# A layer with feed-forward blocks around an S5 and mLSTM mixer

A Trainium2 kernel in Tile, and a series of changes to it. Each change is traced through the code, then its result is given.

The SP queue streams weight blocks from HBM in program order. For each block from `fetch` the Scalar engine rounds a high part into `whi`, the Vector engine forms the remainder in `wlo`, and TensorE accumulates three products in PSUM (high by high, high by low, low by high). `weights` fetches a few blocks ahead of the matmuls that use them, and `after` hooks and the `bg` list place transposes, gate work and S5 steps between those matmuls. In the mixer, `s5` runs a complex recurrence through `drive`, `scan`, `unrotate` and `emit`, while `gates`, `scores` and `heads` build the mLSTM output. Semaphores are generated from each tile's reads and writes, and a tile waits for a slot of its tag before its first write; the printed PSUM pools have four `accb` and four `tpb` banks.

## The inputs

The reference program's inputs, by name, type and shape:

~~~text
x: float32 [1, 256, 2048]
ffn1_norm: float32 [1, 2048]
ffn1_w1: float32 [1, 2048, 5632]
ffn1_w3: float32 [1, 2048, 5632]
ffn1_w2: float32 [1, 5632, 2048]
mix_norm: float32 [1, 2048]
w_in: float32 [1, 2048, 4104]
conv_w: float32 [1, 4, 1024]
conv_b: float32 [1, 1024]
b_i: float32 [1, 4]
b_f: float32 [1, 4]
mlstm_norm: float32 [1, 1024]
lam_re: float32 [1, 64, 64]
lam_im: float32 [1, 64, 64]
log_dt: float32 [1, 64]
b_re: float32 [1, 64, 64, 16]
b_im: float32 [1, 64, 64, 16]
c_re: float32 [1, 64, 16, 64]
c_im: float32 [1, 64, 16, 64]
d_skip: float32 [1, 64, 16]
w_glu: float32 [1, 1024, 1024]
b_glu: float32 [1, 1024]
w_out: float32 [1, 2048, 2048]
ffn2_norm: float32 [1, 2048]
ffn2_w1: float32 [1, 2048, 5632]
ffn2_w3: float32 [1, 2048, 5632]
ffn2_w2: float32 [1, 5632, 2048]
final_norm: float32 [2048]
~~~

## The kernel

This version passes the check below. Parts that the changes do not touch are left out, as marked.

~~~python
from contextlib import ExitStack
import concourse.bass as bass
import concourse.tile as tile
from concourse import mybir
from concourse._compat import with_exitstack
from concourse.masks import make_identity
F32 = mybir.dt.float32
F32R = mybir.dt.float32r
AF = mybir.ActivationFunctionType
ALU = mybir.AluOpType
AX = mybir.AxisListType
PSUM = bass.MemoryType.PSUM
DRAM = bass.MemoryType.DRAM
P = 128
S = 256
TT = S // P
D = 2048
DFF = 5632
KD = D // P
NC = 512
KK = 2
FCH = DFF // NC
HALVES = (6, 5)
H = 4
DV = 256
L = 64
NCK = S // L
QK0, V0, O0, U0 = 0, 1024, 2048, 3080
GATE0 = 3072
GW = 36
NPAIR = 32
NJ = 8
HC = S // 2
EPS = 1e-6
S5_RATE = 0.69
AHEAD = 2
WIDE = 1088
WARM = 8
MORE_WARM = 4
MAGIC = 12582912.0
LOG2E = 1.4426950408889634
LN2_HI, LN2_LO = 0.693359375, -2.12194440054690583e-4
INV2PI = 0.15915494309189535
TWO_PI = 6.283185307179586476925286766559
def _two_pi_parts():
    import math
    parts, rest = [], TWO_PI
    for bits in (8, 8, 8):
        e = math.floor(math.log2(abs(rest)))
        step = 2.0 ** (e - bits + 1)
        part = math.trunc(rest / step) * step
        parts.append(part)
        rest -= part
    parts.append(rest + 2.4492935982947064e-16)
    return parts
class _Layer:
    def __init__(self, ctx, tc, a, out):
        self.ctx, self.tc, self.nc, self.a, self.out = ctx, tc, tc.nc, a, out
        self.hooks = []
        self.bg = []
        self.rate = 1
        self.credit = 0
        self.steps = self.plan()
        self.ahead = []
    def pool(self, name, bufs=1, space=None, ctx=None):
        kw = {"space": space} if space is not None else {}
        if space is None:
            kw["reuse_waits"] = "tile"
        return (ctx or self.ctx).enter_context(self.tc.tile_pool(name=name, bufs=bufs, **kw))
    def after(self, steps, fn):
        self.hooks.append([steps, fn])
    def tick(self):
# ... lines 73 to 84 left out
    def drain_bg(self):
        while self.bg:
            self.bg.pop(0)()
    def bank(self):
        return self.tp.tile([P, 512], F32, name="tpb")
    def pair(self):
        return [self.acc.tile([P, 512], F32, name="accb") for _ in range(TT)]
    def plan(self):
        steps = []
        def add(name, ks, c0, n=NC):
            steps.extend((name, k, KK, c0, n) for k in ks[::KK])
        def ffn(l):
            c0 = 0
            for n in HALVES:
                for c in range(c0, c0 + n):
                    add(f"ffn{l}_w1", range(KD), c * NC)
                    add(f"ffn{l}_w3", range(KD), c * NC)
                for o in range(3 if l == 2 and c0 else 4):
                    add(f"ffn{l}_w2", range(4 * c0, 4 * (c0 + n)), o * NC)
                c0 += n
# ... lines 105 to 122 left out
        return steps
    def weights(self, name, k, kk, c0, n):
        while self.steps and len(self.ahead) <= AHEAD:
            step = self.steps.pop(0)
            self.ahead.append((step, self.fetch(*step)))
        step, w = self.ahead.pop(0)
        assert step == (name, k, kk, c0, n), (step, name, k, kk, c0, n)
        return w
    def fetch(self, name, k, kk, c0, n):
        nc = self.nc
        view = self.wview(name)
        raw = self.wraw.tile([P, KK * NC], F32, name="wraw")[:, :kk * n]
        nc.sync.dma_start(out=raw.rearrange("p (k n) -> p k n", n=n), in_=view[:, k:k + kk, c0:c0 + n])
        hi = self.whi.tile([P, KK * NC], F32R, name="whi")[:, :kk * n]
        nc.scalar.copy(hi, raw)
        lo = self.wlo.tile([P, KK * NC], F32R, name="wlo")[:, :kk * n]
        nc.vector.tensor_sub(lo, raw, hi.bitcast(F32))
        return hi.rearrange("p (k n) -> p k n", n=n), lo.rearrange("p (k n) -> p k n", n=n)
    def step_tok(self, acc, xs, part, w, n, first, last):
# ... lines 142 to 152 left out
        for t, x, wt in todo:
            left.pop(0)
            nc.tensor.matmul(acc[t][:, :n], lhsT=x, rhs=wt, start=first and t not in seen,
                             stop=last and t not in left)
            seen.add(t)
    def gemm_tok(self, acc, xs, view, ks, c0, n, first=True, last=True):
        for i in range(0, len(ks), KK):
            part = ks[i:i + KK]
            w = self.weights(view, part[0][1], len(part), c0, n)
            self.step_tok(acc, xs, part, w, n, first and i == 0, last and i + KK >= len(ks))
            self.tick()
    def start(self, acc, view, gain):
        W = lambda i: self.weights(view, i * KK, KK, 0, NC)
        M = lambda i, w: self.step_tok(acc, self.xs, [(i * KK, 0), (i * KK + 1, 0)], w, NC, i == 0, i == 7)
        T = lambda c, halves=(0, 1): self.transpose_x(c, gain, halves)
        ET = mybir.EngineType
        with self.tc.manual_schedule(engines={ET.PE, ET.Activation, ET.DVE}):
            self.load_x(0)
            T(0, (0,))
            self.ahead.append((self.steps[0], self.fetch(*self.steps.pop(0))))
            T(0, (1,))
            self.warm(MORE_WARM)
            self.ahead.append((self.steps[0], self.fetch(*self.steps.pop(0))))
            self.load_x(1)
            for i in range(8):
                M(i, W(i))
                if i % 2 == 0 and i < 6:
                    T(i // 2 + 1)
                if i % 2 == 0 and i < 4:
                    self.load_x(i // 2 + 2)
                if i >= 4:
                    self.sumsq(i - 4)
        self.finish_rstd()
    def gemm_ch(self, acc, xs, view, nk, c0):
        nc = self.nc
        for k0 in range(0, nk, KK):
            wh, wl = self.weights(view, k0, KK, c0, NC)
            kw = dict(skip_group_check=True)
            o = lambda nt: acc[nt // 2][:, (nt % 2) * S:(nt % 2 + 1) * S]
            ns = lambda nt: slice(nt * P, (nt + 1) * P)
            for kk in range(KK):
                xh, xl = xs(k0 + kk)
                for nt in range(4):
                    st = k0 + kk == 0 and nt % 2 == 0
                    nc.tensor.matmul(o(nt), lhsT=wh[:, kk, ns(nt)], rhs=xh, start=st, stop=False, **kw)
                    nc.tensor.matmul(o(nt), lhsT=wh[:, kk, ns(nt)], rhs=xl, start=False, stop=False, **kw)
            for kk in range(KK):
                xh, xl = xs(k0 + kk)
                sp = k0 + kk == nk - 1
                for nt in range(4):
                    nc.tensor.matmul(o(nt), lhsT=wl[:, kk, ns(nt)], rhs=xh, start=False, stop=sp, **kw)
            self.tick()
    def wview(self, name):
        return self.a[name][0].rearrange("(k p) n -> p k n", p=P)
    def setup(self):
        nc = self.nc
        self.const = self.pool("const")
        self.xp = self.pool("xp")
        self.xTp = self.pool("xTp")
        self.wraw = self.pool("wrawp", 4)
        self.whi = self.pool("whip", 3)
        self.wlo = self.pool("wlop", 3)
        self.small = self.pool("small", 2)
        self.junkp = self.pool("junkp", 1)
        self.s5p = self.pool("s5p", 2)
        self.dram = self.ctx.enter_context(self.tc.tile_pool(name="s5dram", bufs=1, space=DRAM))
        self.acc = self.ctx.enter_context(self.tc.tile_pool(name="acc", bufs=4, space=PSUM))
        self.tp = self.ctx.enter_context(self.tc.tile_pool(name="tp", bufs=4, space=PSUM))
        c = self.const
        self.x = [self.xp.tile([P, TT, NC], F32, name=f"x{i}") for i in range(4)]
        xin = self.a["x"][0].rearrange("(t p) n -> p t n", p=P)
        vec0 = self.s5p.tile([KD, P], F32, name="vec0", tag="s5k0")
        nc.sync.dma_start(out=vec0, in_=self.a["ffn1_norm"][0].rearrange("(k p) -> k p", p=P))
        self.load_x = lambda i, a=0, b=NC: nc.sync.dma_start(out=self.x[i][:, :, a:b],
                                                             in_=xin[:, :, i * NC + a:i * NC + b])
        idle = self.junkp.tile([P, NC + 112], F32, name="junk")[:, :NC]
        nc.vector.memset(idle, 0.0)
        self.idle = idle.bitcast(mybir.dt.bfloat16)[:, :NC]
        self.warm(WARM)
        self.ident = c.tile([P, P], F32, name="ident")
        make_identity(nc, self.ident)
        self.ones = c.tile([P, P], F32, name="ones")
        nc.vector.memset(self.ones, 1.0)
        nc.scalar.activation(self.ones[:, 0:1], self.ones[:, 0:1], AF.Square)
        self.mhalf = c.tile([P, 72], F32, name="mhalf")[:, :8]
        nc.vector.memset(self.mhalf, -0.5)
        self.cols0 = c.tile([P, KD], F32, name="cols0")
# ... lines 240 to 243 left out
        vecs = self.s5p.tile([rows, P], F32, name="vecs", tag="s5k0")
# ... lines 245 to 258 left out
        self.cols = c.tile([P, rows], F32, name="cols")
        def late():
            b = self.bank()
            nc.tensor.transpose(b[:, :rows], vecs, self.ident[:rows, :rows])
            nc.vector.tensor_copy(self.cols, b[:, :rows])
            w = where["b_glu"]
            nc.vector.tensor_scalar(self.cols[:, w:w + 8], self.cols[:, w:w + 8], 0.5, None, op0=ALU.mult)
            w = where["mlstm_norm"]
            nc.vector.tensor_scalar(self.cols[:, w:w + 8], self.cols[:, w:w + 8], 0.5, None, op0=ALU.mult)
        self.after(6, late)
        self.col = lambda name, i: self.cols[:, where[name] + i:where[name] + i + 1]
        self.gcol = c.tile([GW, 1], F32, name="gcol")
# ... lines 271 to 273 left out
        self.wgr = c.tile([P, KD, 2 * H], F32, name="wgr")
    def warm(self, n):
        b = self.bank()
        for i in range(n):
            self.tc.keep_in_program_order(self.nc.tensor.matmul(
                b, lhsT=self.idle[:, :P], rhs=self.idle, start=True, stop=True))
    def new_xT(self):
        self.xh = [None] * 4
        self.xl = [None] * 4
        self.ss = self.small.tile([P, TT, 5], F32, name="ss")
    def square(self, dst, src):
        junk = self.junkp.tile([P, NC], F32, name="junk")[:, :src.shape[-1]]
        return self.nc.scalar.activation(junk, src, AF.Square, accum_out=dst)
    def sumsq(self, c):
        for t in range(TT):
            self.square(self.ss[:, t, c:c + 1], self.x[c][:, t, :])
    def transpose_x(self, c, gain, halves=(0, 1)):
        nc = self.nc
        if halves[0] == 0:
            self.xh[c] = self.xTp.tile([P, 4, S], F32R, name=f"xh{c}")
            self.xl[c] = self.xTp.tile([P, 4, S], F32R, name=f"xl{c}")
        xh, xl = self.xh[c], self.xl[c]
        for half in halves:
            b = self.bank()
            for i in range(2):
                kt = half * 2 + i
                for t in range(TT):
                    o = i * S + t * P
                    nc.tensor.transpose(b[:, o:o + P], self.x[c][:, t, kt * P:(kt + 1) * P], self.ident)
            for i in range(2):
                kt = half * 2 + i
                g = gain(c * 4 + kt)
                src = b[:, i * S:(i + 1) * S]
                nc.scalar.activation(xh[:, kt, :], src, AF.Copy, scale=g)
            for i in range(2):
                kt = half * 2 + i
                g = gain(c * 4 + kt)
                src = b[:, i * S:(i + 1) * S]
                nc.vector.scalar_tensor_tensor(xl[:, kt, :], src, g, xh[:, kt, :].bitcast(F32),
                                               op0=ALU.mult, op1=ALU.subtract)
    def xs(self, k):
        return self.xh[k // 4][:, k % 4, :], self.xl[k // 4][:, k % 4, :]
    def finish_rstd(self):
        nc = self.nc
        tot = self.small.tile([P, TT], F32, name="tot")
        nc.vector.tensor_reduce(tot, self.ss[:, :, 0:4], op=ALU.add, axis=AX.X)
        ms = self.small.tile([P, TT], F32, name="ms")
        nc.vector.tensor_scalar(ms, tot, 1.0 / D, EPS, op0=ALU.mult, op1=ALU.add)
        rstd = self.small.tile([P, TT], F32, name="rstd")
        nc.gpsimd.tensor_tensor(rstd, ms, self.mhalf[:, :TT], op=ALU.pow)
        self.rstd = rstd
    def ffn(self, l, chunk_done):
        nc = self.nc
        w1, w3, w2 = (f"ffn{l}_{n}" for n in ("w1", "w3", "w2"))
        with ExitStack() as ctx:
# ... lines 329 to 332 left out
            for hi_, n in enumerate(HALVES):
                gs = []
                self.rate = self.ffn1_rate if l == 1 else 1
                for c in range(n):
# ... lines 337 to 344 left out
                    for t in range(TT):
                        s.append(fp.tile([P, NC], F32, name=f"s{t}"))
# ... lines 347 to 352 left out
                    gh = gp.tile([P, 4, S], F32R, name="gh")
                    gl = gp.tile([P, 4, S], F32R, name="gl")
# ... lines 355 to 370 left out
    def tail(self, w2, gs, c0):
        nc = self.nc
        V = nc.vector
# ... lines 374 to 376 left out
        for half in range(2):
            col = c * NC + half * W
            ws = []
            for i, k0 in enumerate(range(0, n, 4)):
                raw = self.wraw.tile([P, KK * NC], F32, name="wraw")
                nc.sync.dma_start(out=raw.rearrange("p (k n) -> p k n", n=W),
                                  in_=self.wview(w2)[:, c0 * 4 + k0:c0 * 4 + k0 + 4, col:col + W])
                if half and i < 4:
                    hi = self.xTp.tile([P, 4, S], F32R, name=f"xh{i}").rearrange("p k n -> p (k n)")
                    lo = self.xTp.tile([P, 4, S], F32R, name=f"xl{i}").rearrange("p k n -> p (k n)")
                else:
                    hi = self.whi.tile([P, KK * NC], F32R, name="whi")
                    lo = self.wlo.tile([P, KK * NC], F32R, name="wlo")
# ... lines 390 to 403 left out
        for t in range(TT):
# ... lines 405 to 409 left out
            tot = self.small.tile([P, 1], F32, name=f"ftot{t}")
            V.tensor_reduce(tot, self.ss[:, t, :], op=ALU.add, axis=AX.X)
            V.tensor_scalar(tot, tot, 1.0 / D, EPS, op0=ALU.mult, op1=ALU.add)
            r = self.small.tile([P, 1], F32, name=f"frstd{t}")
# ... lines 414 to 449 left out
    def ffn_ctx(self, l, ctx):
        if l == 1:
            self.s5_params(ctx)
        else:
            nc = self.nc
            fn = self.pool("fnp", ctx=ctx).tile([P, D], F32, name="fn")
            nc.scalar.dma_start(out=fn, in_=self.a["final_norm"].partition_broadcast(P))
            self.fn = fn
    def s5_params(self, ctx):
# ... lines 459 to 461 left out
        V, G = nc.vector, nc.gpsimd
        n = [0]
        def T(w=NPAIR, dt=F32):
            n[0] += 1
            return sp.tile([P, w], dt, name=f"sp{n[0]}")
        lamrow = sp.tile([NPAIR, 2, P], F32, name="lamrow")
        ldrow = sp.tile([1, 64], F32, name="ldrow")
        braw = [sp.tile([P, NPAIR, 16], F32, name=f"braw{i}") for i in range(2)]
        craw = [sp.tile([P, NJ, 64], F32, name=f"craw{i}") for i in range(2)]
        tasks = self.bg
        def load(**kw):
            tasks.append(lambda: nc.gpsimd.dma_start(**kw))
# ... lines 474 to 486 left out
        maskh = sp.tile([P, 2], F32, name="maskh")
        maskg = sp.tile([P, 2], F32, name="maskg")
        maskq = sp.tile([P, 4], F32, name="maskq")
# ... lines 490 to 523 left out
        def f_dt():
            exp_parts(ld, em1, s1, s2)
            V.scalar_tensor_tensor(dt_, em1, 1.0, s1.bitcast(F32), op0=ALU.add, op1=ALU.mult)
            V.tensor_tensor(dt_, dt_, s2.bitcast(F32), op=ALU.mult)
        tasks.append(f_dt)
        s1b, s2b, em1b = T(dt=I32), T(dt=I32), T()
        def f_ea():
            V.tensor_tensor(ar, lr, dt_, op=ALU.mult)
            exp_parts(ar, em1b, s1b, s2b)
            V.tensor_tensor(sc, s1b.bitcast(F32), s2b.bitcast(F32), op=ALU.mult)
            V.scalar_tensor_tensor(ea, em1b, 1.0, s1b.bitcast(F32), op0=ALU.add, op1=ALU.mult)
            V.tensor_tensor(ea, ea, s2b.bitcast(F32), op=ALU.mult)
            V.tensor_tensor(eam1, em1b, sc, op=ALU.mult)
            V.scalar_tensor_tensor(eam1, sc, -1.0, eam1, op0=ALU.add, op1=ALU.add)
        tasks.append(f_ea)
        NA = 8 * NPAIR
# ... lines 540 to 542 left out
        def f_ang():
            V.tensor_tensor(av[:, 0, :], li, dt_, op=ALU.mult)
            for m in range(1, 8):
                V.tensor_scalar(av[:, m, :], av[:, 0, :], float(2 ** m), None, op0=ALU.mult)
            V.tensor_scalar(nn, ang, INV2PI, MAGIC, op0=ALU.mult, op1=ALU.add)
            V.tensor_scalar(nn, nn, MAGIC, None, op0=ALU.subtract)
            for part in _two_pi_parts():
                V.scalar_tensor_tensor(ang, nn, -part, ang, op0=ALU.mult, op1=ALU.add)
            V.tensor_scalar(ang, ang, 0.5, None, op0=ALU.mult)
            V.tensor_tensor(h2, ang, ang, op=ALU.mult)
        tasks.append(f_ang)
        def f_sin():
            cs, f = [], 1.0
            for i in range(1, 7):
                f *= -(2 * i) * (2 * i + 1)
                cs.append(1.0 / f)
            cs = cs[::-1]
            V.tensor_scalar(sh, h2, cs[0], None, op0=ALU.mult)
            for cf in cs[1:]:
                V.scalar_tensor_tensor(sh, sh, cf, h2, op0=ALU.add, op1=ALU.mult)
            V.scalar_tensor_tensor(sh, sh, 1.0, ang, op0=ALU.add, op1=ALU.mult)
# ... lines 564 to 582 left out
        self.R = self.const.tile([P, NPAIR], F32, name="R")
# ... lines 584 to 602 left out
        bb = [[sp.tile([P, NPAIR, 16], F32, name=f"bb{ta}{ri}") for ri in range(2)] for ta in range(2)]
        tb = sp.tile([P, NPAIR, 16], F32, name="tb")
        def cmul(dst, x, yr, yi):
            yr_, yi_ = (y.unsqueeze(2).broadcast_to([P, NPAIR, 16]) for y in (yr, yi))
            V.tensor_tensor(dst[0], x[0], yr_, op=ALU.mult)
            V.tensor_tensor(tb, x[1], yi_, op=ALU.mult)
            V.tensor_tensor(dst[0], dst[0], tb, op=ALU.subtract)
            V.tensor_tensor(dst[1], x[0], yi_, op=ALU.mult)
            V.tensor_tensor(tb, x[1], yr_, op=ALU.mult)
            V.tensor_tensor(dst[1], dst[1], tb, op=ALU.add)
        tasks.append(lambda: cmul(bb[1], braw, fr, fi))
        tasks.append(lambda: cmul(bb[0], bb[1], lbr, lbi))
        self.spill = [[self.dram.tile([P, w], F32, name=f"spill{nm}{j}") for nm, w in
                       (("rot", 1024), ("w1", 512), ("w2", 512), ("k0", 128))] for j in range(NJ)]
        def per_j(j):
# ... lines 618 to 620 left out
            tr = [st.tile([P, 4, 64], F32, name=f"tr{i}") for i in range(2)]
# ... lines 622 to 632 left out
            stg = [st.tile([P, 4, 2, 2, 16], F32, name=f"stg{ri}") for ri in range(2)]
            def stage_b():
                mh = maskh.unsqueeze(1).unsqueeze(3).broadcast_to([P, 4, 2, 16])
                for ri in range(2):
                    for ta in range(2):
                        src = bb[ta][ri][:, ii, :].unsqueeze(2).broadcast_to([P, 4, 2, 16])
                        V.tensor_tensor(stg[ri][:, :, ta], src, mh, op=ALU.mult)
            stc = [st.tile([P, 2, 64], F32, name=f"stc{ri}") for ri in range(2)]
            def stage_c():
                for ri in range(2):
                    src = craw[ri][:, j, :].unsqueeze(1).broadcast_to([P, 2, 64])
                    self.tc.keep_in_program_order(V.tensor_tensor(
                        stc[ri], src, maskg.unsqueeze(2).broadcast_to([P, 2, 64]), op=ALU.mult))
# ... lines 646 to 658 left out
            tw = [st.tile([P, 4, 32], F32, name=f"tw{i}") for i in range(2)]
            def clam():
                w = w2.rearrange("p (a q r) -> p a q r", a=4, q=4)
                lr_, li_ = (v[:, ii].unsqueeze(2).broadcast_to([P, 4, 32]) for v in (lbr, lbi))
                V.tensor_tensor(tw[0], w[:, 0], lr_, op=ALU.mult)
                V.tensor_tensor(tw[1], w[:, 1], li_, op=ALU.mult)
                V.tensor_tensor(w[:, 2], tw[0], tw[1], op=ALU.add)
                V.tensor_tensor(tw[0], w[:, 1], lr_, op=ALU.mult)
                V.tensor_tensor(tw[1], w[:, 0], li_, op=ALU.mult)
                V.tensor_tensor(w[:, 3], tw[0], tw[1], op=ALU.subtract)
            def kzero():
# ... lines 670 to 676 left out
                V.tensor_tensor(k0.rearrange("p (q r) -> p q r", q=4),
                                b[:, 0:32].unsqueeze(1).broadcast_to([P, 4, 32]),
                                maskq.unsqueeze(2).broadcast_to([P, 4, 32]), op=ALU.mult)
            def spill():
                for t, d in zip((rot, w1, w2, k0), self.spill[j]):
                    nc.gpsimd.dma_start(out=d, in_=t)
# ... lines 683 to 688 left out
    def s5_tiles(self, skip=None):
        return [self.s5p.tile([P, w], F32, name=f"s5{nm}") if i != skip else None for i, (nm, w) in
                enumerate((("rot", 1024), ("w1", 512), ("w2", 512), ("k0", 128)))]
    def mixer(self, chunk_done):
        nc = self.nc
        V, G, A = nc.vector, nc.gpsimd, nc.scalar
        self.drain_bg()
        self.rate = 1
        with ExitStack() as ctx:
            ma = self.pool("mixa", ctx=ctx)
            mp = self.pool("mix", ctx=ctx)
            tp2 = self.pool("mix2", 2, ctx=ctx)
            win, wglu, wout = "w_in", "w_glu", "w_out"
            ks = [(k, k) for k in range(KD)]
            rstd = lambda t: self.rstd[:, t:t + 1]
            rB = mp.tile([P, S], F32, name="rB")
            hrstd = mp.tile([P, TT], F32, name="hrstd")
            def make_rB():
                b = self.bank()
                for t in range(TT):
                    dg = tp2.tile([P, S], F32, name="dg", tag="th")[:, :P]
                    V.tensor_scalar(dg, self.ident, rstd(t), None, op0=ALU.mult)
                    nc.tensor.matmul(b[:, t * P:(t + 1) * P], lhsT=self.ones, rhs=dg, start=True, stop=True)
                V.tensor_copy(rB, b[:, :S])
                V.tensor_scalar(hrstd, self.rstd, 0.5, None, op0=ALU.mult)
            self.after(7, make_rB)
            uT = [ma.tile([P, 4, 2, HC], F32, name=f"uT{i}", tag=f"uT{i}") for i in range(2)]
            u4 = [ma.tile([P, 8, HC], F32, name=f"u4{i}", tag=f"u4{i}") for i in range(2)]
            def evac_u(hf, acc):
                for b in range(2):
                    V.tensor_tensor(uT[hf][:, 2 * b:2 * b + 2].rearrange("p j t c -> p j c t"),
                                    acc[b].rearrange("p (j c t) -> p j c t", j=2, t=2),
                                    rB.rearrange("p (c t) -> p c t", t=2).unsqueeze(1).broadcast_to([P, 2, HC, 2]),
                                    op=ALU.mult)
                v4 = u4[hf].rearrange("p (j e) c -> p j e c", e=2)
                for q in range(4):
                    for ta in range(2):
                        r = (q % 2) * 64 + ta * 32
                        nc.gpsimd.dma_start(out=v4[r:r + 32, :, q // 2, :],
                                            in_=uT[hf][q * 32:(q + 1) * 32, :, ta, :])
            yT = ma.tile([P, NJ, S], F32, name="yT")
            yh = ma.tile([P, NJ, S], F32R, name="yh")
            yl = ma.tile([P, NJ, S], F32R, name="yl")
            Ss = [mp.tile([P, 4, HC + 1], F32, name=f"S{i}") for i in range(2)]
            for i in range(2):
                G.memset(Ss[i][:, :, 0:1], 0.0)
            Rt = [mp.tile([P, 4, HC], F32, name=f"Rt{i}") for i in range(2)]
            for i in range(2):
                G.memset(Rt[i][:, :, 0:1], 0.0)
            def s5(j):
                hf, jj = j // 4, j % 4
                env = {}
                def load():
                    rot, w1, w2, k0 = self.s5_tiles()
                    for t, d in zip((rot, w1, w2, k0), self.spill[j]):
                        nc.sync.dma_start(out=t, in_=d)
                    rv = rot.rearrange("p (a q c) -> p a q c", a=2, q=4)
                    At = [mp.tile([P, 2, 4, HC], F32, name=f"A{i}") for i in range(2)]
                    self.tc.keep_in_program_order(A.copy(
                        Rt[j % 2][:, :, 1:], self.R[:, 4 * j:4 * j + 4].unsqueeze(2).broadcast_to([P, 4, HC - 1])))
                    env["t"] = rv, w1, w2, k0, At
                def drive():
                    rv, w1, w2, k0, At = env["t"]
                    bs = [self.bank() for d in range(2)]
                    for b4 in range(4):
                        for d in range(2):
                            ds = slice(d * 64, (d + 1) * 64)
                            nc.tensor.matmul(bs[d][:, b4 * P:(b4 + 1) * P], lhsT=w1[ds, b4 * P:(b4 + 1) * P],
                                             rhs=u4[hf][ds, 2 * jj + b4 % 2, :], start=True, stop=True,
                                             tile_position=(d * 64, 0))
                    for d in range(2):
                        for ri in range(2):
                            x = bs[d][:, ri * S:(ri + 1) * S].rearrange("p (q c) -> p q c", q=2)
                            V.tensor_tensor(At[ri][:, :, d::2, :], x.unsqueeze(1).broadcast_to([P, 2, 2, HC]),
                                            rv[:, :, d::2, :], op=ALU.mult)
                    G.tensor_tensor(At[0][:, 0], At[0][:, 0], At[1][:, 1], op=ALU.add)
                    G.tensor_tensor(At[1][:, 0], At[1][:, 0], At[0][:, 1], op=ALU.subtract)
                def scan():
                    rv, w1, w2, k0, At = env["t"]
                    for a in range(2):
                        x = At[a][:, 0].rearrange("p q c -> p (q c)")
                        V.tensor_tensor_scan(x, Rt[j % 2].rearrange("p q c -> p (q c)"), x, 0.0,
                                             op0=ALU.mult, op1=ALU.add)
                def unrotate():
                    rv, w1, w2, k0, At = env["t"]
                    cs, sn = rv[:, 0], rv[:, 1]
                    zr, zi, Bt = At[0][:, 0], At[1][:, 0], (At[1][:, 1], At[0][:, 1])
                    G.tensor_tensor(Bt[0], zr, cs, op=ALU.mult)
                    G.tensor_tensor(Bt[1], zi, sn, op=ALU.mult)
                    G.tensor_tensor(Ss[0][:, :, 1:], Bt[0], Bt[1], op=ALU.subtract)
                    G.tensor_tensor(Bt[0], zi, cs, op=ALU.mult)
                    G.tensor_tensor(Bt[1], zr, sn, op=ALU.mult)
                    G.tensor_tensor(Ss[1][:, :, 1:], Bt[0], Bt[1], op=ALU.add)
                def emit():
                    rv, w1, w2, k0, At = env["t"]
                    b = self.bank()
                    kw = dict(skip_group_check=True)
                    nc.tensor.matmul(b[:, 0:HC], lhsT=k0, rhs=uT[hf][:, jj, 0, :], start=True, stop=False, **kw)
                    for ta in range(2):
                        for ri in range(2):
                            for q in range(4):
                                qs = slice(q * 32, (q + 1) * 32)
                                o = ((1 - ta) * 2 + ri) * P + q * 32
                                nc.tensor.matmul(b[qs, ta * HC:(ta + 1) * HC], lhsT=w2[:, o:o + 32],
                                                 rhs=Ss[ri][:, q, ta:ta + HC], start=False, stop=(ri == 1),
                                                 tile_position=(0, q * 32), **kw)
                    V.scalar_tensor_tensor(yT[:, j, :], uT[hf][:, jj].rearrange("p t c -> p (t c)"),
                                           self.col("d_skip", j), b[:, :S], op0=ALU.mult, op1=ALU.add)
                def act():
                    A.activation(yT[:, j, :], yT[:, j, :], AF.Gelu_apprx_tanh)
                    A.copy(yh[:, j, :], yT[:, j, :])
                    V.tensor_sub(yl[:, j, :], yT[:, j, :], yh[:, j, :].bitcast(F32))
                return [load, drive, scan, unrotate, emit, act]
            s5_parts = [s5(j) for j in range(NJ)]
            for j in range(NJ + 1):
                now = s5_parts[j] if j < NJ else []
                old = s5_parts[j - 1] if j else []
                self.bg.extend(now[:3] + old[4:5] + now[3:4] + old[5:])
            def u_chunk(hf):
                acc = self.pair()
                self.gemm_ch(acc, self.xs, win, KD, U0 + hf * NC)
                evac_u(hf, acc)
            self.rate = 0
            u_chunk(0)
            wg = mp.tile([P, 2, KD, GW], F32R, name="wg", tag="qkc")
# ... lines 814 to 820 left out
            for k in range(KD):
                xh, xl = self.xs(k)
                for i, (w, x) in enumerate(((0, xh), (0, xl), (1, xh))):
                    nc.tensor.matmul(gbank[0:GW, 0:S], lhsT=wg[:, w, k, :], rhs=x, start=(k == 0 and i == 0),
                                     stop=(k == KD - 1 and i == 2))
            Dm = mp.tile([P, H, 384], F32, name="Dm")
            em = mp.tile([P, TT, H], F32, name="em")
            for i, part in zip((1, 8, 12), self.gates(ma, mp, gbank, rB, Dm, em)):
                self.after(i, part)
            self.rate = S5_RATE
            u_chunk(1)
            oth = mp.tile([P, TT, 1024], F32, name="oth")
            for c in range(2):
                acc = self.pair()
                self.gemm_tok(acc, self.xs, win, ks, O0 + c * NC, NC)
                for t in range(TT):
                    dst = oth[:, t, c * NC:(c + 1) * NC]
                    A.activation(dst, acc[t], AF.Tanh, scale=hrstd[:, t:t + 1])
                    G.tensor_scalar(dst, dst, 1.0, None, op0=ALU.add)
            qkc = mp.tile([P, 8, S], F32, name="qkc", tag="qkc")
            qkp = [None] * 2
            def conv(hf, i):
                j = hf * 4 + i
                src = qkp[hf][:, i, :]
                o = qkc[:, j, :]
                V.tensor_scalar(o, src[:, 3:3 + S], self.col("conv_w", 24 + j), self.col("conv_b", j),
                                op0=ALU.mult, op1=ALU.add)
                for w in range(3):
                    V.scalar_tensor_tensor(o, src[:, w:w + S], self.col("conv_w", w * 8 + j), o,
                                           op0=ALU.mult, op1=ALU.add)
                A.activation(o, o, AF.Silu)
            def scores(h):
                b = self.bank()
                q, k = qkc[:, h, :], qkc[:, 4 + h, :]
                nc.tensor.matmul(b[:, 0:S], lhsT=k[:, 0:P], rhs=q, start=True, stop=True)
                nc.tensor.matmul(b[:, S:S + P], lhsT=k[:, P:S], rhs=q[:, P:S], start=True, stop=True)
                V.scalar_tensor_tensor(Dm[:, h, :], b[:, :384], float(P) ** -0.5, Dm[:, h, :],
                                       op0=ALU.mult, op1=ALU.mult)
            for hf in range(2):
                acc = self.pair()
                self.gemm_ch(acc, self.xs, win, KD, QK0 + hf * NC)
                qkp[hf] = ma.tile([P, WIDE], F32, name=f"qkp{hf}", tag=f"qkp{hf}")[:, :4 * (S + 3)].rearrange("p (j s) -> p j s", j=4)
# ... lines 863 to 868 left out
            vx = []
            hm, hmh, hml = [None], [None] * 2, [None] * 2
            def heads(c):
                banks = [[self.bank() for t in range(TT)] for h in range(2)]
                ss = tp2.tile([P, TT, 2], F32, name="hss")
                den = tp2.tile([P, TT, 2], F32, name="den")
                for h in range(2):
                    hh = 2 * c + h
                    for t in range(TT):
                        o = banks[h][t][:, :DV + 1]
                        nc.tensor.matmul(o, lhsT=Dm[:, hh, t * P:(t + 1) * P], rhs=vx[c][:, 0, h, :],
                                         start=True, stop=(t == 0))
                        if t == 1:
                            nc.tensor.matmul(o, lhsT=Dm[:, hh, S:S + P], rhs=vx[c][:, 1, h, :],
                                             start=False, stop=True)
                        junk = self.junkp.tile([P, NC], F32, name="junk")
                        A.activation(junk[:, :DV], o[:, :DV], AF.Square, accum_out=ss[:, t, h:h + 1])
                        V.tensor_copy(den[:, t, h:h + 1], o[:, DV:])
                V.scalar_tensor_tensor(den, den, -1.0, den, op0=ALU.mult, op1=ALU.max)
                V.tensor_tensor(den, den, em[:, :, 2 * c:2 * c + 2], op=ALU.max)
                V.reciprocal(den, den)
                V.tensor_tensor(ss, ss, den, op=ALU.mult)
                V.tensor_tensor(ss, ss, den, op=ALU.mult)
                V.tensor_scalar(ss, ss, 1.0 / DV, EPS, op0=ALU.mult, op1=ALU.add)
                G.tensor_tensor(ss, ss, self.mhalf[:, 0:4].rearrange("p (t h) -> p t h", t=2), op=ALU.pow)
                V.tensor_tensor(den, den, ss, op=ALU.mult)
                hm[0] = oth.rearrange("p t (h d) -> p t h d", h=H)
                for h in range(2):
                    hh = 2 * c + h
                    for t in range(TT):
                        V.scalar_tensor_tensor(hm[0][:, t, hh, :], banks[h][t][:, :DV], den[:, t, h:h + 1],
                                               oth[:, t, hh * DV:(hh + 1) * DV], op0=ALU.mult, op1=ALU.mult)
            def heads_T(c):
                hmh[c] = ma.tile([P, 4, S], F32R, name=f"hmh{c}", tag=f"qkp{c}")
                hml[c] = ma.tile([P, 4, S], F32R, name=f"hml{c}", tag=f"vx{c}")
                for half in range(2):
                    b = self.bank()
                    hh = 2 * c + half
                    for i in range(2):
                        for t in range(TT):
                            o = i * S + t * P
                            nc.tensor.transpose(b[:, o:o + P], hm[0][:, t, hh, i * P:(i + 1) * P], self.ident)
                    for i in range(2):
                        kt = half * 2 + i
                        g = self.col("mlstm_norm", c * 4 + kt)
                        src = b[:, i * S:(i + 1) * S]
                        A.activation(hmh[c][:, kt, :], src, AF.Copy, scale=g)
                        V.scalar_tensor_tensor(hml[c][:, kt, :], src, g, hmh[c][:, kt, :].bitcast(F32),
                                               op0=ALU.mult, op1=ALU.subtract)
            for c in range(2):
                v = ma.tile([P, WIDE], F32, name=f"vx{c}", tag=f"vx{c}")[:, :4 * (DV + 1)].rearrange("p (t h d) -> p t h d", t=TT, h=2)
                G.memset(v[:, :, :, DV:], 1.0)
                vx.append(v)
                acc = self.pair()
                self.gemm_tok(acc, self.xs, win, ks, V0 + c * NC, NC)
                for t in range(TT):
                    A.activation(v[:, t, :, 0:DV], acc[t].rearrange("p (h d) -> p h d", h=2), AF.Copy, scale=rstd(t))
                if c == 0:
                    for h, n in enumerate((1, 2, 5, 6)):
                        self.after(n, lambda h=h: scores(h))
                    self.after(4, lambda: heads(0))
                    self.after(7, lambda: heads_T(0))
                else:
                    self.after(1, lambda: heads(1))
                    self.after(4, lambda: heads_T(1))
            hx = lambda k: (hmh[k // 4][:, k % 4, :], hml[k // 4][:, k % 4, :])
            def add_x(c, acc):
                for t in range(TT):
                    xt = self.x[c][:, t, :]
                    V.tensor_tensor(xt, acc[t], xt, op=ALU.add)
# ... lines 939 to 951 left out
            hsh = [ma.tile([P, 4, S], F32R, name=f"hsh{i}", tag=f"uT{i}") for i in range(2)]
            hsl = [ma.tile([P, 4, S], F32R, name=f"hsl{i}", tag=f"u4{i}") for i in range(2)]
            def evac_glu(hf, acc):
                for i in range(4):
                    j = hf * 4 + i
                    th = tp2.tile([P, S], F32, name="th")
                    A.activation(th, acc[i // 2][:, (i % 2) * S:(i % 2 + 1) * S], AF.Tanh, scale=0.5,
                                 bias=self.col("b_glu", j))
                    hs = tp2.tile([P, S], F32, name="hs")
                    V.scalar_tensor_tensor(hs.rearrange("p (c t) -> p t c", t=2),
                                           th.rearrange("p (t c) -> p t c", t=2), 1.0,
                                           yT[:, j, :].rearrange("p (t c) -> p t c", t=2), op0=ALU.add, op1=ALU.mult)
                    A.activation(hsh[hf][:, i, :], hs, AF.Copy, scale=0.5)
                    V.scalar_tensor_tensor(hsl[hf][:, i, :], hs, 0.5, hsh[hf][:, i, :].bitcast(F32),
                                           op0=ALU.mult, op1=ALU.subtract)
            for hf in range(2):
                acc = self.pair()
                self.gemm_ch(acc, lambda k: (yh[:, k, :], yl[:, k, :]), wglu, NJ, hf * NC)
                evac_glu(hf, acc)
            sx = lambda k: (hsh[k // 4][:, k % 4, :], hsl[k // 4][:, k % 4, :])
            for c in range(4):
# ... lines 973 to 976 left out
    def gates(self, ma, mp, gbank, rB, Dm, em):
        nc = self.nc
        V, G, A = nc.vector, nc.gpsimd, nc.scalar
        raw = ma.tile([GW, 4, S], F32, name="g_rows", tag="vx1")
        rows = raw[0:H]
        more = ma.tile([H, 4, S], F32, name="g_more", tag="qkp1")
        E = ma.tile([H, NCK, S], F32, name="g_E", tag="vx0")
# ... lines 984 to 988 left out
        zero = mp.tile([H, L], F32, name="g_zero")
        mp_ = mp.tile([H, NCK + 1], F32, name="g_mp")
        ec = mp.tile([P, 8, H], F32, name="g_ec")
        def rows_part():
# ... lines 993 to 1016 left out
            V.tensor_tensor(mr, bc, M, op=ALU.add)
            V.tensor_scalar(oneh, self.ident[0:H, 0:H].unsqueeze(2).broadcast_to([H, H, P]), -1.0, None, op0=ALU.mult)
        def columns_part():
            b = self.bank()
            src = [E[:, c, 0:P] for c in range(NCK)] + [E[:, c, P:S] for c in (2, 3)] + [mr[:, 0:P], mr[:, P:S]]
            for i, s in enumerate(src):
                nc.tensor.transpose(b[:, i * H:(i + 1) * H], s, self.ident[0:H, 0:H])
            V.tensor_copy(ec, b[:, 0:8 * H].rearrange("p (i h) -> p i h", h=H))
            A.activation(em, ec[:, 6:8, :], AF.Exp, scale=-1.0)
        def matrix_part():
            for h2 in range(2):
                b = self.bank()
                for hh in range(2):
                    nc.tensor.matmul(b[:, hh * S:(hh + 1) * S], lhsT=oneh[:, h2 * 2 + hh, :], rhs=M,
                                     start=True, stop=True)
                for hh in range(2):
                    h = h2 * 2 + hh
                    mb = b[:, hh * S:(hh + 1) * S]
                    for o, c0, n in ((0, 0, NCK), (S, NCK, NCK // 2)):
                        t0 = S - n * L
                        V.tensor_tensor(Dm[:, h, o:o + n * L].rearrange("p (c t) -> p c t", c=n),
                                        mb[:, t0:].rearrange("p (c t) -> p c t", c=n),
                                        ec[:, c0:c0 + n, h:h + 1].broadcast_to([P, n, L]), op=ALU.add)
                    V.tensor_scalar(Dm[:, h, :], Dm[:, h, :], 0.0, None, op0=ALU.min)
                    A.activation(Dm[:, h, :], Dm[:, h, :], AF.Exp)
            for o in (0, S):
                v = Dm[:, :, o:o + P]
                G.affine_select(out=v, in_=v, pattern=[[0, H], [1, P]], compare_op=ALU.is_ge, fill=0.0,
                                base=0, channel_multiplier=-1)
# ... lines 1046 to 1050 left out
        def then(gain):
            def done(c):
                if c == 0:
                    self.new_xT()
                self.sumsq(c)
                if c == 3:
                    self.finish_rstd()
                    self.after(2, lambda: self.transpose_x(c, gain))
                else:
                    self.after(1, lambda: self.transpose_x(c, gain))
            return done
# ... lines 1062 to 1064 left out
        def done(c):
            if c == 0:
                self.new_xT()
            self.sumsq(c)
            for t in range(TT):
                nc.gpsimd.tensor_tensor(self.x[c][:, t, :], self.x[c][:, t, :], self.fn[:, c * NC:(c + 1) * NC],
                                        op=ALU.mult)
        self.ffn(2, done)
@with_exitstack
def layer_kernel(ctx: ExitStack, tc: tile.TileContext, a: dict, out: bass.AP):
    ET = mybir.EngineType
    with tc.manual_schedule(engines={ET.SP}):
        _Layer(ctx, tc, a, out).run()
_INS = ["x", "ffn1_norm", "ffn1_w1", "ffn1_w3", "ffn1_w2", "mix_norm", "w_in", "conv_w", "conv_b", "b_i", "b_f",
        "mlstm_norm", "lam_re", "lam_im", "log_dt", "b_re", "b_im", "c_re", "c_im", "d_skip", "w_glu", "b_glu",
        "w_out", "ffn2_norm", "ffn2_w1", "ffn2_w3", "ffn2_w2", "final_norm"]
_OUT = (1, S, D)
def kernel(**inputs):
# ... lines 1083 to 1089 left out
    for name in _INS:
        v = _np.ascontiguousarray(inputs[name])
        arrays[f"in_{name}_dram"] = v
        args[name] = nc.dram_tensor(f"in_{name}_dram", v.shape, _mybir.dt.from_np(v.dtype), kind="ExternalInput").ap()
    out = nc.dram_tensor("out_0_dram", _OUT, F32, kind="ExternalOutput").ap()
# ... lines 1095 to 1099 left out
~~~

## The check

Each version is built for the chip and then run in the instruction-level simulator with its race detector on. The run must end, and the outputs must be finite and agree with the reference within bounds. A version can fail by a data race (a PSUM bank conflict among them), a semaphore race, a deadlock, NaN or inf, wrong values, a read of memory that it has not written, or a refusal by the build. The simulator fills memory that was never written with NaN and refuses most reads of bytes that still belong to an earlier tile. Tile gives a tile its slot at its first write; tiles of one tag take their slots in the order in which the code first writes them, while other ready work may be reordered; a deadlock over slots is found when the kernel is built.

## Change 1, to the kernel above

~~~diff
--- before.py
+++ after.py
@@ -735,6 +735,9 @@
             Rt = [mp.tile([P, 4, HC], F32, name=f"Rt{i}") for i in range(2)]
             for i in range(2):
                 G.memset(Rt[i][:, :, 0:1], 0.0)
+            w1x = [mp.tile([P, 4, 2, P], F32, name=f"w1x{i}") for i in range(2)]
+            for i in range(2):
+                G.memset(w1x[i], 0.0)
             def s5(j):
                 hf, jj = j // 4, j % 4
                 env = {}
@@ -896,8 +899,7 @@
                 for h in range(2):
                     hh = 2 * c + h
                     for t in range(TT):
-                        V.scalar_tensor_tensor(hm[0][:, t, hh, :], banks[h][t][:, :DV], den[:, t, h:h + 1],
-                                               oth[:, t, hh * DV:(hh + 1) * DV], op0=ALU.mult, op1=ALU.mult)
+                        A.activation(hm[0][:, t, hh, :], hm[0][:, t, hh, :], AF.Copy, scale=den[:, t, h:h + 1])
             def heads_T(c):
                 hmh[c] = ma.tile([P, 4, S], F32R, name=f"hmh{c}", tag=f"qkp{c}")
                 hml[c] = ma.tile([P, 4, S], F32R, name=f"hml{c}", tag=f"vx{c}")
~~~

The change adds two zeroed tiles `w1x` to the mixer's `mix` pool and makes the last loop of `heads` scale `hm[0]` in place by `den` on the Scalar engine. Two things are to be checked: whether `hm[0]` already holds the product of `oth` and `banks[h][t]` when it is scaled, and whether the `mix` pool has room for both `w1x` tiles.

`hm[0] = oth.rearrange("p t (h d) -> p t h d", h=H)` issues no instruction; it is a view of `oth`. Before `heads`, `oth` is written by `A.activation(dst, acc[t], AF.Tanh, scale=hrstd[:, t:t + 1])` and then by `G.tensor_scalar(dst, dst, 1.0, None, op0=ALU.add)`. It therefore holds tanh plus one.

The numerators lie in `banks[h][t][:, :DV]`. Two instructions in `heads` still read these banks: the Square activation, which keeps only row sums in `ss` and sends its elements to `junk`, and the copy of column `DV` into `den`. The removed `V.scalar_tensor_tensor` was the only one that multiplied the numerators into `hm[0]`. The new activation scales tanh plus one by `den` alone, and `heads_T` transposes that into `hmh` and `hml`, so the numerators reach the output only through the row sums in `ss` that scale `den`.

Each `w1x` tile takes 4 * 2 * 128 * 4 = 4096 bytes per partition, 8 KiB for both. Only the `G.memset` touches them, and no line reads them, so they alter no value. The output is wrong through `hm[0]`.

Verdict: it gives wrong values.

Result: the version gave wrong values.

~~~text
output 0 (1, 256, 2048): relative error 1.366e+00 (under 2e-2 is asked for); farthest at (0, 44, 187): -73.57896423339844 for 84.0728759765625
~~~

## Change 2, to the kernel above

~~~diff
--- before.py
+++ after.py
@@ -743,36 +743,39 @@
                     for t, d in zip((rot, w1, w2, k0), self.spill[j]):
                         nc.sync.dma_start(out=t, in_=d)
                     rv = rot.rearrange("p (a q c) -> p a q c", a=2, q=4)
-                    At = [mp.tile([P, 2, 4, HC], F32, name=f"A{i}") for i in range(2)]
+                    At = [mp.tile([P, 4, HC], F32, name=f"A{i}") for i in range(4)]
                     self.tc.keep_in_program_order(A.copy(
                         Rt[j % 2][:, :, 1:], self.R[:, 4 * j:4 * j + 4].unsqueeze(2).broadcast_to([P, 4, HC - 1])))
                     env["t"] = rv, w1, w2, k0, At
                 def drive():
                     rv, w1, w2, k0, At = env["t"]
-                    bs = [self.bank() for d in range(2)]
-                    for b4 in range(4):
-                        for d in range(2):
-                            ds = slice(d * 64, (d + 1) * 64)
-                            nc.tensor.matmul(bs[d][:, b4 * P:(b4 + 1) * P], lhsT=w1[ds, b4 * P:(b4 + 1) * P],
-                                             rhs=u4[hf][ds, 2 * jj + b4 % 2, :], start=True, stop=True,
-                                             tile_position=(d * 64, 0))
-                    for d in range(2):
-                        for ri in range(2):
-                            x = bs[d][:, ri * S:(ri + 1) * S].rearrange("p (q c) -> p q c", q=2)
-                            V.tensor_tensor(At[ri][:, :, d::2, :], x.unsqueeze(1).broadcast_to([P, 2, 2, HC]),
-                                            rv[:, :, d::2, :], op=ALU.mult)
-                    G.tensor_tensor(At[0][:, 0], At[0][:, 0], At[1][:, 1], op=ALU.add)
-                    G.tensor_tensor(At[1][:, 0], At[1][:, 0], At[0][:, 1], op=ALU.subtract)
+                    bs = [self.bank(), self.bank()]
+                    for q2 in range(2):
+                        for e in range(2):
+                            for d in range(2):
+                                ri, q, ds = d ^ e, 2 * q2 + d, slice(d * 64, (d + 1) * 64)
+                                o = (ri * 2 + q2) * P
+                                nc.tensor.matmul(bs[ri][:, q * P:(q + 1) * P], lhsT=w1[ds, o:o + P],
+                                                 rhs=u4[hf][ds, 2 * jj + q2, :], start=True, stop=True,
+                                                 tile_position=(d * 64, 0))
+                    X = [b.rearrange("p (q c) -> p q c", q=4) for b in bs]
+                    cs, sn = rv[:, 0], rv[:, 1]
+                    V.tensor_tensor(At[0], X[0], cs, op=ALU.mult)
+                    V.tensor_tensor(At[3], X[0], sn, op=ALU.mult)
+                    V.tensor_tensor(At[1], X[1], sn, op=ALU.mult)
+                    V.tensor_tensor(At[2], X[1], cs, op=ALU.mult)
+                    G.tensor_tensor(At[0], At[0], At[1], op=ALU.add)
+                    G.tensor_tensor(At[2], At[2], At[3], op=ALU.subtract)
                 def scan():
                     rv, w1, w2, k0, At = env["t"]
-                    for a in range(2):
-                        x = At[a][:, 0].rearrange("p q c -> p (q c)")
+                    for a in (0, 2):
+                        x = At[a].rearrange("p q c -> p (q c)")
                         V.tensor_tensor_scan(x, Rt[j % 2].rearrange("p q c -> p (q c)"), x, 0.0,
                                              op0=ALU.mult, op1=ALU.add)
                 def unrotate():
                     rv, w1, w2, k0, At = env["t"]
                     cs, sn = rv[:, 0], rv[:, 1]
-                    zr, zi, Bt = At[0][:, 0], At[1][:, 0], (At[1][:, 1], At[0][:, 1])
+                    zr, zi, Bt = At[0], At[2], (At[1], At[3])
                     G.tensor_tensor(Bt[0], zr, cs, op=ALU.mult)
                     G.tensor_tensor(Bt[1], zi, sn, op=ALU.mult)
                     G.tensor_tensor(Ss[0][:, :, 1:], Bt[0], Bt[1], op=ALU.subtract)
~~~

The change splits each pair of `A` tiles into four and makes `drive` gather its matmuls by real and imaginary part, one `bs` bank each. Two things are to be checked: whether matmuls at row positions 0 and 64 are never in flight together on one `bs` bank, and whether the four `At` tiles carry the right products through `scan` and `unrotate`.

In the new loop `ri` is `d ^ e`, and `tile_position=(d * 64, 0)` follows `d`. For `q2` = 0 the issue order is: row position 0 into `bs[0]`, row position 64 into `bs[1]`, row position 0 into `bs[1]`, row position 64 into `bs[0]`. The second and third matmuls are neighbours in the code, and both write all 128 partitions of `bs[1]`, at columns 128–255 and 0–127.

Their columns are disjoint and both run on PE, so neither needs the other's data, and no semaphore wait stands between them; only their order in the PE queue separates them. The Trainium skill's TensorE page lets matmuls on different row tiles run concurrently, with starts about 4 ns apart. Its PSUM page makes two such writes into one bank and quadrant a collision, an error from 4 fp32 columns up; here there are 128. The replaced loop gave each `d` its own bank.

The products are right: `At[0]` plus `At[1]` is Xr·cs + Xi·sn, `At[2]` minus `At[3]` is Xi·cs − Xr·sn, and `scan` and `unrotate` use tiles 0 and 2. The unordered writes to `bs[1]` remain.

Verdict: it fails with a data race.

Result: the version failed with a data race.

~~~text
PsumBankConflict: PSUM bank conflict (core 0): PE WRITE(tpb_6908) and the earlier PE WRITE(tpb_6908) both use PSUM bank 5, partitions 0-31, and nothing orders them: the earlier instruction is PE instruction #3777 and engine PE is only synchronized with PE instructions through #3655. PSUM collision: two Tensor Engine matmuls from different row tiles (stationary operands at SBUF partitions 64 and 0, tiling mode 64x128) write the same PSUM bank quadrant (partitions 0-127 and 0-127) without ordering. The PE array runs different row tiles of one tiling mode concurrently; on trn2 this is NRT error 1004 (PSUM_COLLISION) at 4 or more fp32 columns per matmul and silently wrong sums at 1-2 columns. Order the two with a semaphore wait, or put them on different banks. (neuron-cc's scheduler fences such pairs, in a pass concourse does not run; Tile serializes the accesses to each PSUM bank.)
[cut]
~~~

## Change 3, to the kernel above

~~~diff
--- before.py
+++ after.py
@@ -33,7 +33,7 @@
 HC = S // 2
 EPS = 1e-6
 S5_RATE = 0.69
-AHEAD = 2
+AHEAD = 3
 WIDE = 1088
 WARM = 8
 MORE_WARM = 4
@@ -706,7 +706,7 @@
             def make_rB():
                 b = self.bank()
                 for t in range(TT):
-                    dg = tp2.tile([P, S], F32, name="dg", tag="th")[:, :P]
+                    dg = mp.tile([P, 4, HC], F32, name="dg", tag=f"A{t}")[:, 0, :]
                     V.tensor_scalar(dg, self.ident, rstd(t), None, op0=ALU.mult)
                     nc.tensor.matmul(b[:, t * P:(t + 1) * P], lhsT=self.ones, rhs=dg, start=True, stop=True)
                 V.tensor_copy(rB, b[:, :S])
@@ -735,44 +735,51 @@
             Rt = [mp.tile([P, 4, HC], F32, name=f"Rt{i}") for i in range(2)]
             for i in range(2):
                 G.memset(Rt[i][:, :, 0:1], 0.0)
+            w1x = [mp.tile([P, 4, 2, P], F32, name=f"w1x{i}") for i in range(2)]
+            for i in range(2):
+                G.memset(w1x[i], 0.0)
             def s5(j):
                 hf, jj = j // 4, j % 4
                 env = {}
                 def load():
-                    rot, w1, w2, k0 = self.s5_tiles()
-                    for t, d in zip((rot, w1, w2, k0), self.spill[j]):
+                    rot, _, w2, k0 = self.s5_tiles(1)
+                    for t, d in zip((rot, w2, k0), (self.spill[j][0],) + tuple(self.spill[j][2:])):
                         nc.sync.dma_start(out=t, in_=d)
+                    w1 = w1x[j % 2]
+                    for d in range(2):
+                        nc.sync.dma_start(out=w1[d * 64:(d + 1) * 64, :, d, :], in_=self.spill[j][1]
+                                          [d * 64:(d + 1) * 64, :].rearrange("p (r c) -> p r c", c=P))
                     rv = rot.rearrange("p (a q c) -> p a q c", a=2, q=4)
-                    At = [mp.tile([P, 2, 4, HC], F32, name=f"A{i}") for i in range(2)]
+                    At = [mp.tile([P, 4, HC], F32, name=f"A{i}") for i in range(4)]
                     self.tc.keep_in_program_order(A.copy(
                         Rt[j % 2][:, :, 1:], self.R[:, 4 * j:4 * j + 4].unsqueeze(2).broadcast_to([P, 4, HC - 1])))
                     env["t"] = rv, w1, w2, k0, At
                 def drive():
                     rv, w1, w2, k0, At = env["t"]
-                    bs = [self.bank() for d in range(2)]
-                    for b4 in range(4):
-                        for d in range(2):
-                            ds = slice(d * 64, (d + 1) * 64)
-                            nc.tensor.matmul(bs[d][:, b4 * P:(b4 + 1) * P], lhsT=w1[ds, b4 * P:(b4 + 1) * P],
-                                             rhs=u4[hf][ds, 2 * jj + b4 % 2, :], start=True, stop=True,
-                                             tile_position=(d * 64, 0))
-                    for d in range(2):
-                        for ri in range(2):
-                            x = bs[d][:, ri * S:(ri + 1) * S].rearrange("p (q c) -> p q c", q=2)
-                            V.tensor_tensor(At[ri][:, :, d::2, :], x.unsqueeze(1).broadcast_to([P, 2, 2, HC]),
-                                            rv[:, :, d::2, :], op=ALU.mult)
-                    G.tensor_tensor(At[0][:, 0], At[0][:, 0], At[1][:, 1], op=ALU.add)
-                    G.tensor_tensor(At[1][:, 0], At[1][:, 0], At[0][:, 1], op=ALU.subtract)
+                    X = []
+                    for ri in range(2):
+                        b = self.bank()
+                        for q in range(4):
+                            nc.tensor.matmul(b[:, q * P:(q + 1) * P], lhsT=w1[:, ri * 2 + q // 2, q % 2, :],
+                                             rhs=u4[hf][:, 2 * jj + q // 2, :], start=True, stop=True)
+                        X.append(b.rearrange("p (q c) -> p q c", q=4))
+                    cs, sn = rv[:, 0], rv[:, 1]
+                    V.tensor_tensor(At[0], X[0], cs, op=ALU.mult)
+                    V.tensor_tensor(At[3], X[0], sn, op=ALU.mult)
+                    V.tensor_tensor(At[1], X[1], sn, op=ALU.mult)
+                    V.tensor_tensor(At[2], X[1], cs, op=ALU.mult)
+                    G.tensor_tensor(At[0], At[0], At[1], op=ALU.add)
+                    G.tensor_tensor(At[2], At[2], At[3], op=ALU.subtract)
                 def scan():
                     rv, w1, w2, k0, At = env["t"]
-                    for a in range(2):
-                        x = At[a][:, 0].rearrange("p q c -> p (q c)")
+                    for a in (0, 2):
+                        x = At[a].rearrange("p q c -> p (q c)")
                         V.tensor_tensor_scan(x, Rt[j % 2].rearrange("p q c -> p (q c)"), x, 0.0,
                                              op0=ALU.mult, op1=ALU.add)
                 def unrotate():
                     rv, w1, w2, k0, At = env["t"]
                     cs, sn = rv[:, 0], rv[:, 1]
-                    zr, zi, Bt = At[0][:, 0], At[1][:, 0], (At[1][:, 1], At[0][:, 1])
+                    zr, zi, Bt = At[0], At[2], (At[1], At[3])
                     G.tensor_tensor(Bt[0], zr, cs, op=ALU.mult)
                     G.tensor_tensor(Bt[1], zi, sn, op=ALU.mult)
                     G.tensor_tensor(Ss[0][:, :, 1:], Bt[0], Bt[1], op=ALU.subtract)
@@ -954,10 +961,10 @@
             def evac_glu(hf, acc):
                 for i in range(4):
                     j = hf * 4 + i
-                    th = tp2.tile([P, S], F32, name="th")
+                    th = mp.tile([P, 4, HC], F32, name="th", tag=f"A{i % 2}").rearrange("p q c -> p (q c)")[:, :S]
                     A.activation(th, acc[i // 2][:, (i % 2) * S:(i % 2 + 1) * S], AF.Tanh, scale=0.5,
                                  bias=self.col("b_glu", j))
-                    hs = tp2.tile([P, S], F32, name="hs")
+                    hs = mp.tile([P, 4, HC], F32, name="hs", tag=f"A{2 + i % 2}").rearrange("p q c -> p (q c)")[:, :S]
                     V.scalar_tensor_tensor(hs.rearrange("p (c t) -> p t c", t=2),
                                            th.rearrange("p (t c) -> p t c", t=2), 1.0,
                                            yT[:, j, :].rearrange("p (t c) -> p t c", t=2), op0=ALU.add, op1=ALU.mult)
~~~

The change raises `AHEAD` to 3, replaces the row-tiled `drive` matmuls by full-height ones over zero-padded `w1x`, splits `At` into four tiles, and moves `dg`, `th` and `hs` onto their tags. Two things are to be checked: whether three `whi` and `wlo` slots let the extra fetch wait without a deadlock, and whether the `w1x` blocks outside each DMA's half stay zero.

With `AHEAD` at 3, `weights` fills `ahead` to four entries and pops one, so fetches up to step i+3 are written before the matmuls of step i. The four `wraw` slots take four raw blocks. Steps i to i+2 hold the three `whi` and `wlo` slots, so the copy and subtraction of step i+3 wait for step i's matmuls.

Those matmuls need step i's `hi` and `lo`, which already have slots, and x tiles. In `start`, where PE, Activation and DVE keep program order, `T(i // 2 + 1)` follows an even `M(i, W(i))`, so the x tiles of step i come from the `T(0, ...)` calls before the loop or are written at least two steps earlier, ahead of the waiting copy. Outside `start`, `gemm_tok` and `gemm_ch` also go from `weights` to step i's matmuls, so what these matmuls need is written in the code before the waiting copy. The matmuls run and free the slot, and no circle closes.

`G.memset(w1x[i], 0.0)` clears the whole tile. The loads write only `w1[d * 64:(d + 1) * 64, :, d, :]`, the same bytes for every `j`, so the opposite half of block `d` stays zero. `evac_u` fills all 128 partitions of `u4` (`r` is 0, 32, 64, 96), so those rows add zero, and block `q % 2` yields its own half's product.

Verdict: it passes the check.

Result: the version passed the check.

## Change 4, to the kernel above

~~~diff
--- before.py
+++ after.py
@@ -1027,17 +1027,15 @@
             for h2 in range(2):
                 b = self.bank()
                 for hh in range(2):
-                    nc.tensor.matmul(b[:, hh * S:(hh + 1) * S], lhsT=oneh[:, h2 * 2 + hh, :], rhs=M,
-                                     start=True, stop=True)
-                for hh in range(2):
                     h = h2 * 2 + hh
                     mb = b[:, hh * S:(hh + 1) * S]
-                    for o, c0, n in ((0, 0, NCK), (S, NCK, NCK // 2)):
-                        t0 = S - n * L
-                        V.tensor_tensor(Dm[:, h, o:o + n * L].rearrange("p (c t) -> p c t", c=n),
-                                        mb[:, t0:].rearrange("p (c t) -> p c t", c=n),
-                                        ec[:, c0:c0 + n, h:h + 1].broadcast_to([P, n, L]), op=ALU.add)
-                    V.tensor_scalar(Dm[:, h, :], Dm[:, h, :], 0.0, None, op0=ALU.min)
+                    nc.tensor.matmul(mb, lhsT=oneh[:, h, :], rhs=M, start=True, stop=True)
+                    for c in range(NCK):
+                        V.tensor_scalar(Dm[:, h, c * L:(c + 1) * L], mb[:, c * L:(c + 1) * L], ec[:, c, h:h + 1], 0.0,
+                                        op0=ALU.add, op1=ALU.min)
+                    for c in (2, 3):
+                        V.tensor_scalar(Dm[:, h, S + (c - 2) * L:S + (c - 1) * L], mb[:, c * L:(c + 1) * L],
+                                        ec[:, 2 + c, h:h + 1], 0.0, op0=ALU.add, op1=ALU.min)
                     A.activation(Dm[:, h, :], Dm[:, h, :], AF.Exp)
             for o in (0, S):
                 v = Dm[:, :, o:o + P]
~~~

The change makes `matrix_part` issue each head's matmul just before its reads and fuses the add and the minimum into one `tensor_scalar` per 64-column block. Two things are to be checked: whether the second matmul into bank `b` is kept apart from the Vector reads of its first half, and whether each block pairs the right `ec` column with the right `mb` and `Dm` columns.

Bank `b` is one tile of 512 fp32 columns, and each head takes 256 of them. For `hh` = 0 the matmul writes columns 0–255 and six `V.tensor_scalar` instructions read them. The matmul for `hh` = 1 then writes columns 256–511 of the same tile. Dependencies inside a PSUM tile are tracked by bank, so this matmul waits for the six reads although the columns differ. Its `start=True` clears written-bits, not data, as the PSUM page of the Trainium skill states, and the first half has been read by then.

The replaced code added `ec` column c to `mb` columns 64c onward for c = 0 to 3. It then added `ec` columns 4 and 5 to `mb` columns 128 and 192, stored at `Dm` columns 256 and 320. The first new loop keeps the four pairs. In the second, c = 2 uses `ec[:, 4, ...]`, `mb` 128 and `Dm` 256, and c = 3 uses `ec[:, 5, ...]`, `mb` 192 and `Dm` 320. The six blocks of 64 cover all 384 columns before `AF.Exp`, and `op1=ALU.min` with 0.0 is the former clamp.

Verdict: it passes the check.

Result: the version passed the check.

## Change 5, on top of change 3

~~~diff
--- before.py
+++ after.py
@@ -33,10 +33,9 @@
 HC = S // 2
 EPS = 1e-6
 S5_RATE = 0.69
-AHEAD = 3
+AHEAD = 2
 WIDE = 1088
-WARM = 8
-MORE_WARM = 4
+WARM = 7
 MAGIC = 12582912.0
 LOG2E = 1.4426950408889634
 LN2_HI, LN2_LO = 0.693359375, -2.12194440054690583e-4
@@ -167,11 +166,11 @@
         T = lambda c, halves=(0, 1): self.transpose_x(c, gain, halves)
         ET = mybir.EngineType
         with self.tc.manual_schedule(engines={ET.PE, ET.Activation, ET.DVE}):
-            self.load_x(0)
+            self.load_x(0, 0, NC // 2)
             T(0, (0,))
             self.ahead.append((self.steps[0], self.fetch(*self.steps.pop(0))))
+            self.load_x(0, NC // 2, NC)
             T(0, (1,))
-            self.warm(MORE_WARM)
             self.ahead.append((self.steps[0], self.fetch(*self.steps.pop(0))))
             self.load_x(1)
             for i in range(8):
@@ -706,7 +705,7 @@
             def make_rB():
                 b = self.bank()
                 for t in range(TT):
-                    dg = mp.tile([P, 4, HC], F32, name="dg", tag=f"A{t}")[:, 0, :]
+                    dg = tp2.tile([P, S], F32, name="dg", tag="th")[:, :P]
                     V.tensor_scalar(dg, self.ident, rstd(t), None, op0=ALU.mult)
                     nc.tensor.matmul(b[:, t * P:(t + 1) * P], lhsT=self.ones, rhs=dg, start=True, stop=True)
                 V.tensor_copy(rB, b[:, :S])
@@ -751,8 +750,8 @@
                                           [d * 64:(d + 1) * 64, :].rearrange("p (r c) -> p r c", c=P))
                     rv = rot.rearrange("p (a q c) -> p a q c", a=2, q=4)
                     At = [mp.tile([P, 4, HC], F32, name=f"A{i}") for i in range(4)]
-                    self.tc.keep_in_program_order(A.copy(
-                        Rt[j % 2][:, :, 1:], self.R[:, 4 * j:4 * j + 4].unsqueeze(2).broadcast_to([P, 4, HC - 1])))
+                    A.copy(Rt[j % 2][:, :, 1:],
+                           self.R[:, 4 * j:4 * j + 4].unsqueeze(2).broadcast_to([P, 4, HC - 1]))
                     env["t"] = rv, w1, w2, k0, At
                 def drive():
                     rv, w1, w2, k0, At = env["t"]
@@ -899,7 +898,8 @@
                 V.tensor_scalar(ss, ss, 1.0 / DV, EPS, op0=ALU.mult, op1=ALU.add)
                 G.tensor_tensor(ss, ss, self.mhalf[:, 0:4].rearrange("p (t h) -> p t h", t=2), op=ALU.pow)
                 V.tensor_tensor(den, den, ss, op=ALU.mult)
-                hm[0] = oth.rearrange("p t (h d) -> p t h d", h=H)
+                if c == 0:
+                    hm[0] = mp.tile([P, TT, H, DV], F32, name="hm", tag="qkc")
                 for h in range(2):
                     hh = 2 * c + h
                     for t in range(TT):
@@ -931,10 +931,10 @@
                 for t in range(TT):
                     A.activation(v[:, t, :, 0:DV], acc[t].rearrange("p (h d) -> p h d", h=2), AF.Copy, scale=rstd(t))
                 if c == 0:
-                    for h, n in enumerate((1, 2, 5, 6)):
-                        self.after(n, lambda h=h: scores(h))
-                    self.after(4, lambda: heads(0))
-                    self.after(7, lambda: heads_T(0))
+                    for h in range(H):
+                        scores(h)
+                    self.after(1, lambda: heads(0))
+                    self.after(4, lambda: heads_T(0))
                 else:
                     self.after(1, lambda: heads(1))
                     self.after(4, lambda: heads_T(1))
@@ -961,10 +961,10 @@
             def evac_glu(hf, acc):
                 for i in range(4):
                     j = hf * 4 + i
-                    th = mp.tile([P, 4, HC], F32, name="th", tag=f"A{i % 2}").rearrange("p q c -> p (q c)")[:, :S]
+                    th = tp2.tile([P, S], F32, name="th")
                     A.activation(th, acc[i // 2][:, (i % 2) * S:(i % 2 + 1) * S], AF.Tanh, scale=0.5,
                                  bias=self.col("b_glu", j))
-                    hs = mp.tile([P, 4, HC], F32, name="hs", tag=f"A{2 + i % 2}").rearrange("p q c -> p (q c)")[:, :S]
+                    hs = tp2.tile([P, S], F32, name="hs")
                     V.scalar_tensor_tensor(hs.rearrange("p (c t) -> p t c", t=2),
                                            th.rearrange("p (t c) -> p t c", t=2), 1.0,
                                            yT[:, j, :].rearrange("p (t c) -> p t c", t=2), op0=ALU.add, op1=ALU.mult)
~~~

The change restores `AHEAD` and the `th` tiles, trims the warm-up, splits the first `x` load, unpins the `Rt` copy, runs all `scores` at once and gives `hm` a tile tagged `qkc`. Two things are to be checked: whether every read of `qkc` precedes the first write of `hm`, and whether each `Rt` copy stays ordered against the scans that read that buffer.

Tag `qkc` has one slot in `mix`; `qkc` and `hm` both take 8192 bytes per partition. Besides `conv`, which produces `qkc`, its readers are the two matmuls of each `scores(h)`. With `c == 0`, `for h in range(H):` writes all eight of them at once. Only afterwards does `self.after(1, lambda: heads(0))` register the code whose last loop first writes `hm`.

Each `scores` takes one `tpb` bank and frees it by its own multiply into `Dm`. The four banks of `heads` come later in that tag, so they cannot starve `scores`. The reads finish, the slot is released and `hm` is written. `heads(1)` reuses the same tile through `if c == 0:`.

The `Rt` copy writes `Rt[j % 2]`, and `scan` of the same `j` reads it. In the `bg` list `load` of `j` precedes `scan` of `j` and follows `scan` of `j - 2`. Both touch one tracked tile, so read-after-write and write-after-read waits survive without the pin. The split `x` load also holds: `T(0, (0,))` reads columns 0–255, and 256–511 are loaded before `T(0, (1,))`.

Verdict: it passes the check.

Result: the version passed the check.
